# A change to a kernel

A Trainium2 kernel in raw Bass. Each change is traced through the code before it is run; then its result is given, and at the end why.

## The inputs

From the reference program:

~~~python
D_MODEL = 1024
BATCH = 1
SEQ = 256
DEPTH = 1
MEM_LEN = 256
HEAD_DIM = 64
LRU_WIDTH = D_MODEL // 2
LRU_BLOCKS = 8
LRU_BLOCK_W = LRU_WIDTH // LRU_BLOCKS
CONV_W = 4
LRU_C = 8.0
MOBA_HEADS = 4
MOBA_WIDTH = MOBA_HEADS * HEAD_DIM
MOBA_BLOCK = 256
MOBA_TOPK = 3
Q_CHUNK = 128
MEM_HEADS = 4
MEM_WIDTH = MEM_HEADS * HEAD_DIM
MIX_WIDTH = LRU_WIDTH + MOBA_WIDTH + MEM_WIDTH
IN_WIDTH = 2 * LRU_WIDTH + 3 * MOBA_WIDTH + MEM_WIDTH
D_FF = ((8 * D_MODEL // 3 + 127) // 128) * 128
NORM_EPS = 1e-6
DEPTH_2 = 2
CONV_DIM = 512
CONV_WIDTH = 3
NSA_HEADS = 8
NSA_GROUPS = 2
HEADS_PER_GROUP = NSA_HEADS // NSA_GROUPS
ROT_DIM = HEAD_DIM // 4
ROPE_THETA = 500000.0
CMP_BLOCK = 32
CMP_STRIDE = 16
CMP_HIDDEN = 256
SLC_BLOCK = 64
N_SELECT = 16
WINDOW = 512
MEM_HEAD_DIM = 128
D_FF_2 = 2816
Q_BLOCK = 128
EPS = 1e-6
NEG = -1e30
BIG = 1e30
MIX_IN = 3 * CONV_DIM + NSA_HEADS * HEAD_DIM + 6 * NSA_GROUPS * HEAD_DIM + 3 * NSA_HEADS + MEM_HEADS * MEM_HEAD_DIM + 3 * D_MODEL
def setup_inputs(seed=0):
    out = dict(first_inputs(seed))
    for name, value in second_inputs(seed + 1).items():
        if name != "x":
            out[name + "_2"] = value
    return out
def setup_inputs(seed=0):
    import zlib
    import numpy as np
    out = dict(_drawn_inputs(seed))
    spreads = {}
    factors = {'ffn1_norm': 3.093,
     'mix_norm': 3.153,
     'mem_norm': 8.0,
     'lru_a_b': 55.08,
     'lru_x_b': 46.236,
     'moba_q_norm': 8.0,
     'moba_k_norm': 8.0,
     'mem_q_norm': 8.0,
     'mem_k_norm': 8.0,
     'ffn2_norm': 10.843,
     'mem_norm_2': 39.869,
     'cmp_pos_k_2': 64.0,
     'cmp_k_b1_2': 200.0,
     'cmp_v_b1_2': 200.0,
     'lru_conv_b': 4.967,
     'ffn1_norm_pre_2': 38.467,
     'ffn1_norm_post_2': 55.275,
     'mix_norm_post_2': 30.786,
     'cmp_pos_v_2': 8.0,
     'cmp_k_w1_2': 8.0,
     'cmp_k_w2_2': 8.0,
     'cmp_v_w1_2': 8.0,
     'cmp_v_w2_2': 8.0,
     'w_branch_nsa_2': 6.361,
     'ffn2_norm_pre_2': 44.349,
     'ffn2_norm_post_2': 64.0,
     'conv_w_2': 4.635,
     'w_branch_conv_2': 4.719}
    for name, (base, spread) in spreads.items():
        noise = np.random.default_rng([zlib.crc32(name.encode()), seed]).standard_normal(out[name].shape)
        drawn = base * np.exp(spread * noise) if base else spread * noise
        out[name] = __import__('jax').numpy.asarray(drawn.astype(out[name].dtype))
    for name, factor in factors.items():
        out[name] = (out[name] * factor).astype(out[name].dtype)
    return out
~~~

## The kernel

This version passes the check below. Parts that the changes do not touch are left out, as marked.

~~~python
from contextlib import ExitStack
import numpy as np
import concourse.bass as bass
from concourse import mybir
F32 = mybir.dt.float32
F32R = mybir.dt.float32r
I32 = mybir.dt.int32
ALU = mybir.AluOpType
ACT = mybir.ActivationFunctionType
AX_X = mybir.AxisListType.X
P = 128
T = 256
TT = T // P
D = 1024
KD = D // P
# ... lines 16 to 22 left out
HD = 64
MEM_HD = 128
LRU_TILES = 4
# ... lines 26 to 28 left out
CMP_BLOCK, CMP_STRIDE = 32, 16
N_CMP = T // CMP_STRIDE - 1
CMP_HIDDEN = 256
CMP_PAIRS = CMP_BLOCK // 2
GROUPS = 2
NSA_HEADS = 8
GATES = 3 * NSA_HEADS
ROT = 8
ROPE_THETA = 500000.0
UNIT = 2048
# ... lines 39 to 44 left out
B1_LRU_X, B1_QK, B1_VC, B1_LRU_G, B1_OUT = B1_MEM + 2, B1_MEM + 4, B1_MEM + 6, B1_MEM + 8, B1_MEM + 10
# ... lines 46 to 50 left out
L_KV, L_Q, L_KVS, L_QMEM, L_STEPS = L_CONV + 6, L_CONV + 7, L_CONV + 9, L_CONV + 11, L_CONV + 13
L_MERGE = [L_STEPS + k for k in (0, 3, 6, 7)] + [L_STEPS + k for k in range(8, 16)]
L_CMP = (L_STEPS + 1, L_STEPS + 4)
# ... lines 54 to 61 left out
F1_LRU_G = (16, 17)
F1_HEADS = {"q": 12, "k": 13, "mem_k": 14, "mem_q": 15}
F_MEMK, F_MEMV, F_CONV, F_KV, F_GATE, F_Q, F_GATE_T, F_KVS, F_QMEM, F_PLAIN = 0, 2, 4, 10, 11, 12, 14, 15, (17, 20), 18
F_MERGE = [21, 24, 29, 32] + list(range(34, 42))
F_CMP, F_HID, F_ROT, F_KCVC, F_FILLS = (22, 27), (26, 31), (23, 25, 28, 30), 33, 42
assert F1_FILLS % 3 == 0 and F_FILLS % 3 == 0
# ... lines 68 to 86 stand in the diff
    at = 0
    for name, width in widths:
        table[name] = (at, width)
        at += width
    return at
B1P_N = columns(B1P, [("a_w", 512), ("x_w", 512), ("conv_w", 16), ("conv_b", 4), ("a_b", 4), ("x_b", 4),
                      ("lam", 4), ("g_mem", 8), ("g_heads", 4)])
LP_N = columns(LP, [("gate_w", KD * GATES), ("k_w2", 256), ("v_w2", 128), ("k_b1", 2), ("v_b1", 2),
                    ("pos_k", 16), ("pos_v", 16), ("conv_w", 12), ("g_mem", 8)])
CONST = {}
CONST_N = columns(CONST, [("ident", P), ("causal", 384), ("zero", 1), ("cmp_mask", TT * 16),
                          ("cmp_valid", TT), ("inv_freq", ROT)])
ALIBI_N = 4 * 384
class Section:
    def __init__(self, layer=None):
        self.layer = layer
    def at(self, first, per_layer, k):
        return k if self.layer is None else self.layer * per_layer + (first + k)
# ... lines 105 to 110 left out
    def fill(self, f):
        return self.at(F1_FILLS, F_FILLS, f)
def wait(eng, sem, value):
    if not isinstance(value, int) or value > 0:
        eng.wait_ge(sem, value)
class Steps:
    def __init__(self, eng, sem, first, per_layer):
        self.eng, self.sem, self.totals = eng, sem, (first, per_layer)
    def enter(self, sec):
        self.sec, self.n = sec, 0
# ... lines 121 to 131 left out
class Job:
    def __init__(self, q, k, v, bias, scale, keys, causal, m, row, tile, first, last, factor=None):
        self.q, self.k, self.v, self.bias, self.scale = q, k, v, bias, scale
        self.keys, self.causal, self.m, self.row = keys, causal, m, row
        self.tile, self.first, self.last, self.factor = tile, first, last, factor
        self.key_tiles = -(-keys // P)
        self.tile_done = last and (m == P or row > 0)
    def width(self, i):
        return min(self.keys, P * (i + 1)) if self.causal else self.keys
    def rows(self, kt):
        return min(P, self.keys - P * kt)
    def span(self, kt):
        return P * kt if self.causal else 0
    def blocks(self):
        return [(kt, i, T * kt + P * i - self.span(kt))
                for kt in range(self.key_tiles) for i in range(TT) if P * i >= self.span(kt)]
    def pt_width(self):
        return T * self.key_tiles - sum(self.span(kt) for kt in range(self.key_tiles))
def build(nc, stream, b1_params, l_params, pre_in, post_in, x_in, mem1_in, mem2_in, pos_in, const_in, alibi_in, out):
    with ExitStack() as ctx:
# ... lines 152 to 159 left out
        def new(name, shape, dtype=F32):
            return place(name, shape, room(4 * int(np.prod(shape[1:]))), dtype)
        raw = new("raw", [P, RING, UNIT])
        hi = new("hi", [P, RING, UNIT], F32R)
        lo = new("lo", [P, RING, UNIT], F32R)
        x = new("x", [P, TT, D])
        r_scaled = room(8192)
# ... lines 167 to 175 stand in the diff
        memkT = place("memkT", [P, 4, T], r_memk)
        lru_y = place("lru_y", [P, LRU_TILES, T], r_memk)
        memv = new("memv", [P, TT, 512])
        r_big = room(24576)
        mem_in = place("mem_in", [P, TT, D], r_big)
        memT_hi = place("memT_hi", [P, KD, T], r_big + 8192, F32R)
        memT_lo = place("memT_lo", [P, KD, T], r_big + 16384, F32R)
        lru_in = place("lru_in", [P, LRU_TILES, T + CONV_W - 1], r_big)
        lru_xb = place("lru_xb", [P, LRU_TILES, T], r_big + 4160)
        lru_r = place("lru_r", [P, LRU_TILES, T], r_big + 4160 + 4096)
        lru_i = place("lru_i", [P, LRU_TILES, T], r_big + 4160 + 2 * 4096)
        lru_m = place("lru_m", [P, LRU_TILES, T], r_big)
        lru_a = place("lru_a", [P, LRU_TILES, T], r_big + 4160 + 3 * 4096)
# ... lines 189 to 191 left out
        merge = place("merge", [P, 3 * KD * T], r_big)
# ... lines 193 to 209 left out
        qT = place("qT", [P, 4, T], r_qT)
# ... lines 211 to 214 left out
        headT = place("headT", [P, 8, T], r_headT)
# ... lines 216 to 219 left out
        v_sb = new("v_sb", [P, TT, 2, P])
        r_prob = room(4096)
        prob = place("prob", [P, 2, TT, T], r_prob)
# ... lines 223 to 228 left out
        probT = place("probT", [P, 2, 512], r_pT)
# ... lines 230 to 237 left out
        hid = [new(f"hid{c}", [P, 2, GROUPS * N_CMP]) for c in range(2)]
        kcT = new("kcT", [P, GROUPS * N_CMP])
        vc = new("vc", [P, GROUPS, HD])
        gates = new("gates", [P, TT, GATES])
# ... lines 242 to 251 left out
        lam_t = new("lam_t", [P, 7, LRU_TILES])
# ... lines 253 to 261 left out
        ident = cst("ident")
        causal = cst("causal")
        cmp_mask = cst("cmp_mask").rearrange("p (i n) -> p i n", i=TT)
        def psum(name):
            return ctx.enter_context(nc.psum_tensor(name, [P, 4, 512], F32))
        acc = psum("acc")
        work = psum("work")
        def sem(name):
            return ctx.enter_context(nc.semaphore(name))
        landed = [sem(f"landed{s}") for s in range(RING)]
        hi_ready, lo_ready, unit_used = sem("hi_ready"), sem("lo_ready"), sem("unit_used")
        ident_loaded, x_loaded, mem_loaded = sem("ident_loaded"), [sem(f"x_loaded{i}") for i in range(TT)], sem("mem_loaded")
        tables_loaded, half_set = sem("tables_loaded"), sem("half_set")
        sq_ready, pow_asked, pow_ready = sem("sq_ready"), sem("pow_asked"), sem("pow_ready")
        xs_ready, xT_ready = sem("xs_ready"), sem("xT_ready")
        xhi_ready, xlo_ready = sem("xhi_ready"), sem("xlo_ready")
        pre_loaded, post_loaded = sem("pre_loaded"), sem("post_loaded")
        silu_ready, h_ready = sem("silu_ready"), sem("h_ready")
        hThi_ready, hTlo_ready = sem("hThi_ready"), sem("hTlo_ready")
        sum0_ready, sum1_ready = sem("sum0_ready"), sem("sum1_ready")
        ysq_ready, x_ready = sem("ysq_ready"), sem("x_ready")
# ... lines 283 to 289 stand in the diff
                                                      sem("lam_ready"))
        xb_ready, lru_a_ready, m2_ready, mult_ready, lruy_ready, lruhi_ready = (
            sem("xb_ready"), sem("lru_a_ready"), sem("m2_ready"), sem("mult_ready"), sem("lruy_ready"),
            sem("lruhi_ready"))
        lrulo_ready, gelu_ready = sem("lrulo_ready"), sem("gelu_ready")
        gwhi_ready, gwlo_ready = sem("gwhi_ready"), sem("gwlo_ready")
        hi_piece = sem("hi_piece")
        conv_ready, convhi_ready, convlo_ready = sem("conv_ready"), sem("convhi_ready"), sem("convlo_ready")
        rot_ready, cmpx_ready, cmphi_ready, cmplo_ready = (sem("rot_ready"), sem("cmpx_ready"),
                                                           sem("cmphi_ready"), sem("cmplo_ready"))
        br_half, gate_ready = sem("br_half"), sem("gate_ready")
        br_read, merged_ready = sem("br_read"), sem("merged_ready")
        mhi_ready, mlo_ready = sem("mhi_ready"), sem("mlo_ready")
        stored = sem("stored")
# ... lines 304 to 311 stand in the diff
                    return headT[HD * (h % 2):HD * (h % 2) + HD, 2 * kind + h // 2, :]
                made = []
                for h in range(4):
                    made.append(Job(
                        q=lambda i, h=h: head(0, h)[:, P * i:P * i + P], k=lambda n, h=h: head(1, h)[:, 0:n],
                        v=lambda kt, h=h: v_sb[:, kt, h // 2, HD * (h % 2):HD * (h % 2) + HD],
                        bias=lambda i, n, h=h: alibi[:, h, P * i:P * i + n], scale=HD ** -0.5, keys=T,
                        causal=True, m=HD, row=HD * (h % 2), tile=h // 2, first=True, last=True))
                for h in range(4):
                    made.append(Job(
                        q=lambda i, h=h: head(2, h)[:, P * i:P * i + P], k=lambda n, h=h: head(3, h)[:, 0:n],
                        v=lambda kt, h=h: memv[:, kt, T + HD * h:T + HD * h + HD],
                        bias=lambda i, n: cst("zero").to_broadcast([P, n]), scale=HD ** -0.5, keys=T,
                        causal=False, m=HD, row=HD * (h % 2), tile=2 + h // 2, first=True, last=True))
                return made
            made = []
            for h in range(4):
                made.append(Job(
                    q=lambda i, h=h: qmemT[:, h, P * i:P * i + P], k=lambda n, h=h: memkT[:, h, 0:n],
# ... lines 331 to 357 stand in the diff
            b = 2 if t < 4 else 1
            return br_hi[b][:, t % 4, :], br_lo[b][:, t % 4, :]
# ... lines 360 to 383 left out
        def _(sp):
            def load(sec, n, at, trip=0, static=False):
                wait(sp, lo_ready, sec.unit(n - RING + 1) + trip * RING)
# ... lines 387 to 456 left out
        def _(act):
            def split_high(sec, n, trip=0):
                s = n % RING
                wait(act, unit_used, sec.unit(n - RING + 1) + trip * RING)
                act.wait_ge(landed[s], sec.landed(n) + trip * 16)
                nc.scalar.activation(hi[:, s, :], raw[:, s, :], ACT.Copy).then_inc(hi_ready, 1)
            def high_piece(sec, n, begin, end):
                s = n % RING
                if begin == 0:
                    act.wait_ge(unit_used, sec.unit(n - RING + 1))
                    act.wait_ge(landed[s], sec.landed(n))
                nc.scalar.activation(hi[:, s, begin:end], raw[:, s, begin:end], ACT.Copy).then_inc(hi_ready if end == UNIT else hi_piece, 1)
            def load_pre(sec, r):
                row = r if sec.layer is None else sec.layer * 3 + (3 + r)
# ... lines 471 to 485 left out
            def mem_high(sec, r, gain):
                act.wait_ge(xT_ready, sec.at(16, 16, 4 + r + 1))
                for c in range(2):
                    kt = 2 * r + c
                    ins = nc.scalar.activation(memT_hi[:, kt, :], work[:, 2 + r % 2, T * c:T * c + T], ACT.Copy,
                                               scale=gain[:, kt:kt + 1])
                ins.then_inc(xhi_ready, 1)
            def ffn(sec, u0, k, begin=None, mem_gain=None, more=True):
# ... lines 494 to 523 left out
                nc.scalar.activation(hT_last[0].rearrange("p f t -> p (f t)"), h_sb, ACT.Copy).then_inc(hThi_ready, 1)
# ... lines 525 to 542 left out
            def copy_out(bank, dst, func=ACT.Copy):
                nc.scalar.activation(dst, bank, func).then_inc(evac_done, 1)
            def pair(tile, w):
                return tile[:, 2 * w:2 * w + 2, :].rearrange("p c t -> p (c t)")
            def exps(sec, n, job):
                for i in range(TT):
                    act.wait_ge(scored, sec.at(2 * JOBS[0], 2 * JOBS[1], 2 * n + i + 1))
                    p = prob[:, n % 2, i, 0:job.width(i)]
                    nc.scalar.activation(p, p, ACT.Exp, bias=soft[:, n % 2, 0, i:i + 1], scale=-1.0,
# ... lines 552 to 562 stand in the diff
            load_pre(sec, 0)
            act.dma_start(const[:, P:CONST_N], const_in[:, P:CONST_N]).then_inc(tables_loaded, 16)
# ... lines 565 to 593 left out
            nc.scalar.activation(lam_t[:, 1, :], lam_t[:, 0, :], ACT.Exp).then_inc(lam_exp, 1)
            for w in range(2):
                bank = by_unit(sec, F1_LRU_X + w, B1_LRU_X + w)
                nc.scalar.activation(lru_in[:, 2 * w:2 * w + 2, CONV_W - 1:], bank.rearrange("p (c t) -> p c t", c=2),
                                     ACT.Copy).then_inc(evac_done, 1)
# ... lines 599 to 604 left out
            for i in range(TT):
                bank = by_unit(sec, F1_VC + i, B1_VC + 1)
                nc.scalar.activation(v_sb[:, i, :, :].rearrange("p s n -> p (s n)"), bank[:, 0:T], ACT.Copy)
                nc.scalar.activation(heads1[:, i, 8:12, :].rearrange("p h d -> p (h d)"), bank[:, T:2 * T],
                                     ACT.Copy).then_inc(evac_done, 1)
            for w in range(4):
                bank = by_small(sec, F1_GATE + w, S1_GATE + w)
                dst, bias = (lru_r, b1p("a_b")) if w < 2 else (lru_i, b1p("x_b"))
# ... lines 613 to 615 left out
                ins.then_inc(evac_done, 1)
            def head_out(name):
                kind = HEADS[name]
                nc.scalar.activation(pair(headT, kind), by_small(sec, F1_HEADS[name], S1_HEADS[name]), ACT.Copy,
                                     scale=b1p("g_heads")[:, kind:kind + 1]).then_inc(evac_done, 1)
            for name in ("q", "k", "mem_k"):
                head_out(name)
# ... lines 623 to 645 stand in the diff
            act.wait_ge(evac_done, F1_FILLS)
            nc.scalar.activation(lru_g, lru_g, ACT.Gelu_apprx_tanh).then_inc(gelu_ready, 1)
            split_high(sec, B1_OUT + 3)
            act.wait_ge(lruy_ready, 1)
            nc.scalar.activation(mix_hi[:, 0:LRU_TILES, :], lru_y, ACT.Copy).then_inc(lruhi_ready, 1)
            split_high(sec, B1_OUT + 4)
# ... lines 652 to 660 left out
            with act.Fori(0, LAYERS) as layer:
# ... lines 662 to 720 left out
                for c in range(2):
                    nc.scalar.activation(cmp_hi[c], cmp_x[c].rearrange("p m g n -> p m (g n)"), ACT.Copy).then_inc(cmphi_ready, 1)
# ... lines 723 to 731 left out
                def step_work(kind, k):
# ... lines 733 to 739 left out
                    elif kind == "hid":
# ... lines 741 to 744 left out
                        ins.then_inc(evac_done, 1)
                    elif kind == "rot":
                        copy_out(by_small(sec, F_ROT[k], S_ROT[k]), pair(headT, k))
                    else:
                        bank = by_small(sec, F_KCVC, S_KCVC)
                        nc.scalar.activation(kcT, bank[:, 0:GROUPS * N_CMP], ACT.Copy)
                        copy_out(bank[0:N_CMP, T:T + GROUPS * HD], vc[0:N_CMP, :, :].rearrange("p g d -> p (g d)"))
                def sigmoid(b):
                    g = merge[:, KD * T * b:KD * T * (b + 1)]
# ... lines 754 to 785 stand in the diff
                sigmoid(BRANCHES[2])
                for w in range(3, 6):
                    split_high(sec, L_BR + w + 2)
                for c in range(4):
                    act.wait_ge(merged_ready, layer * 4 + c + 1)
                    nc.scalar.activation(pair(merged_hi, c), pair(merged, c), ACT.Copy).then_inc(mhi_ready, 1)
# ... lines 792 to 803 left out
        def _(dve):
# ... lines 805 to 809 left out
            def low_piece(sec, n, begin, end, count):
                s = n % RING
                if end == UNIT:
                    dve.wait_ge(hi_ready, sec.unit(n + 1))
                else:
                    dve.wait_ge(hi_piece, sec.at(*PIECES, count))
                ins = nc.vector.tensor_tensor(lo[:, s, begin:end], raw[:, s, begin:end], hi[:, s, begin:end].bitcast(F32), ALU.subtract)
                if end == UNIT:
                    ins.then_inc(lo_ready, 1)
# ... lines 819 to 916 left out
            def score(sec, n, job):
                dve.wait_ge(qk_ready, sec.at(*JOBS, n + 1))
                nc.vector.memset(soft[:, n % 2, 2, :], 0.0)
# ... lines 920 to 926 stand in the diff
                dve.wait_ge(exp_ready, sec.at(2 * JOBS[0], 2 * JOBS[1], 2 * n + 2))
                step.link(nc.vector.reciprocal(soft[:, n % 2, 2, :], soft[:, n % 2, 1, :]))
                for i in range(TT):
                    p = prob[:, n % 2, i, 0:job.width(i)]
                    if job.factor is None:
                        ins = nc.vector.tensor_scalar(p, p, soft[:, n % 2, 2, i:i + 1], None, ALU.mult)
                    else:
                        ins = nc.vector.tensor_scalar(p, p, soft[:, n % 2, 2, i:i + 1], job.factor(i), ALU.mult, ALU.mult)
                    ins.then_inc(p_ready, 1)
            def low_tile(sec, job):
                if job.tile_done:
                    dve.wait_ge(tile_hi, sec.at(*TILES, job.tile + 1))
                    high, low = tile_dst(sec, job.tile)
                    nc.vector.tensor_tensor(low, tile_bank(job.tile), high.bitcast(F32), ALU.subtract).then_inc(tile_lo, 1)
# ... lines 941 to 949 left out
            def begin():
# ... lines 951 to 953 left out
                nc.vector.tensor_scalar(lam_t[:, 2, :], lam, -1.0, 0.0, ALU.mult, ALU.max).then_inc(lam_asked, 1)
                nc.vector.tensor_tensor(lam_t[:, 0, :], lam, lam_t[:, 6, :], ALU.min).then_inc(lam_asked, 1)
# ... lines 956 to 982 left out
            for half in range(2):
                split_low(sec, B1_LRU_X + half + 3)
                dve.wait_ge(evac_done, F1_LRU_X + half + 1)
# ... lines 986 to 1005 left out
            dve.wait_ge(evac_done, F1_QK + 2)
# ... lines 1007 to 1009 left out
            head_scaled(6, 0, 8)
            split_low(sec, B1_VC + 3)
# ... lines 1012 to 1030 stand in the diff
                    dve.wait_ge(lru_a_ready, c + 1)
                    step.link(nc.vector.tensor_tensor(lru_y[:, c, :], lru_a[:, c, :], lru_a[:, c, :], ALU.mult))
# ... lines 1033 to 1043 stand in the diff
            step.after(xi)
            step.link(nc.vector.tensor_tensor(lru_xb, lru_xb, lru_r, ALU.mult))
            for c in range(LRU_TILES):
                ins = nc.vector.tensor_tensor_scan(lru_m[:, c, :], lru_a[:, c, :], lru_xb[:, c, :], 0.0, ALU.mult, ALU.add)
            step.link(ins)
            dve.wait_ge(gelu_ready, 1)
            nc.vector.tensor_tensor(lru_y, lru_m, lru_g, ALU.mult).then_inc(lruy_ready, 1)
# ... lines 1051 to 1079 left out
            with dve.Fori(0, LAYERS) as layer:
# ... lines 1081 to 1136 left out
                dve.wait_ge(evac_done, sec.fill(F_GATE_T + 1))
# ... lines 1138 to 1156 left out
                def step_work(kind, k):
                    if kind == "merge":
                        split_low(sec, L_MERGE[k] + 2)
# ... lines 1160 to 1188 stand in the diff
                    dve.wait_ge(mhi_ready, layer * 4 + c + 1)
                    c2 = slice(2 * c, 2 * c + 2)
                    nc.vector.tensor_tensor(merged_lo[:, c2, :], merged[:, c2, :], merged_hi[:, c2, :].bitcast(F32),
                                            ALU.subtract).then_inc(mlo_ready, 1)
                for w in range(6):
# ... lines 1194 to 1200 stand in the diff
                    dve.wait_ge(gate_ready, layer * 3 + b + 1)
                    for k in range(2):
# ... lines 1203 to 1236 left out
        def _(pe):
# ... lines 1238 to 1253 left out
            def bank_free(sec, f, trip=0):
                wait(pe, evac_done, sec.fill(f - 2) + trip * 3)
# ... lines 1256 to 1262 left out
            def rows(sec, n, f, a=(xT_hi, xT_lo)):
                for half in range(2):
                    rows_unit(sec, n, f, half, a)
# ... lines 1266 to 1288 left out
            def channels(sec, n, f, trip=0, a=(xT_hi, xT_lo), begin=0, end=2 * KD):
                if begin == 0:
                    bank_free(sec, f, trip)
                    parts_ready(sec, n, trip)
                last = channel_steps(work[:, f % 3, :], n, a, begin, end)
                if end == 2 * KD:
                    last.then_inc(unit_used, 1)
# ... lines 1296 to 1378 left out
            def output(sec, n, a, ready, first=0):
# ... lines 1380 to 1385 left out
                for i in range(TT):
                    for c in range(2):
                        if i == 0 and c == 1:
                            parts_ready(sec, n + 3)
                        last = rows_half(n + 2 + c, 1 - first, i, acc[:, 2 * i + c, :], *a, first, ready if (c, i) == (0, 0) else None)
                        if (i, c) == (0, 1):
# ... lines 1392 to 1425 stand in the diff
            x_transposed(sec, 0)
            ffn(sec, B1_FFN1, 0, 0, mem=True)
# ... lines 1428 to 1445 left out
            def head_turn(name):
                kind = HEADS[name]
                transposes(sec, F1_HEADS[name], lambda c, i: heads1[:, i, 4 * kind + 2 * c:4 * kind + 2 * c + 2, :].rearrange("p h d -> p (h d)"))
            pe.wait_ge(heads_ready, 2)
            for name in ("q", "k", "mem_k"):
# ... lines 1451 to 1471 stand in the diff
                elif kt == KD - 1:
                    pe.wait_ge(tile_lo, jobs[-1].tile + 1)
                elif kt == 0:
                    pe.wait_ge(lrulo_ready, 1)
            output(sec, B1_OUT, (mix_hi, mix_lo), mixed_ready, first=1)
            x_transposed(sec, 3)
            ffn(sec, B1_FFN2, 1, F1_FILLS)
            with pe.Fori(0, LAYERS) as layer:
# ... lines 1480 to 1501 left out
                pe.wait_ge(evac_done, sec.fill(F_GATE + 1))
# ... lines 1503 to 1530 left out
                def compressed_out():
                    k_w2, v_w2 = (lp(name).rearrange("p (t d) -> p t d", t=2) for name in ("k_w2", "v_w2"))
                    pe.wait_ge(evac_done, sec.fill(F_HID[1] + 1))
# ... lines 1534 to 1543 left out
                def step_work(kind, k):
                    if kind == "merge":
                        channels(sec, L_MERGE[k], F_MERGE[k])
                    elif kind == "cmp":
                        compressed(k)
                    elif kind == "hid":
                        hidden(k)
                    elif kind == "rot":
                        pe.wait_ge(rot_ready, layer + 1)
                        if k == 1:
                            bank_free(sec, F_HID[0])
                        transposes(sec, F_ROT[k], lambda c, i: rot[:, i, 4 * k + 2 * c:4 * k + 2 * c + 2, :].rearrange("p h d -> p (h d)"))
                    else:
                        compressed_out()
                assert F_HID[0] - 2 > F_CMP[0] and F_ROT[3] + 1 >= F_HID[1] - 2 > F_CMP[1]
                operands = {0: F_QMEM[1] + 1, FIRST_NSA: F_ROT[3] + 1, FIRST_NSA + 2: F_KCVC + 1}
# ... lines 1560 to 1579 stand in the diff
                        pe.wait_ge(br_read, layer * 12 + (2 * w - 2))
                    parts_ready(sec, n)
# ... lines 1582 to 1587 left out
                            last.then_inc(br_half, 1)
                    last.then_inc(unit_used, 1)
# ... lines 1590 to 1596 stand in the diff
                pe.wait_ge(tile_lo, sec.at(*TILES, TILES[1]))
                branch(4)
# ... lines 1599 to 1629 left out
def ffn_units(w_in, w_out):
# ... lines 1631 to 1636 left out
    order = list(into[0])
# ... lines 1638 to 1640 left out
def output_units(w, first=0):
# ... lines 1642 to 1647 left out
    for name, value in fields.items():
        at, n = table[name]
# ... lines 1650 to 1656 left out
        at = 64 * (n % 2)
        t[at:at + 64, n // 2, at:at + 64] = w[n]
    return t
def constants():
    q = np.arange(P)
    made = np.zeros((P, CONST_N), np.float32)
    def put(name, value):
        at, n = CONST[name]
# ... lines 1665 to 1734 left out
~~~

## The check

Each version is built for the chip and then run in the instruction-level simulator with its race detector on. The run must end, and the outputs must be finite and agree with the reference within bounds. A version can fail by a data race, a semaphore race, a deadlock, NaN or inf, wrong values, a read of memory that it has not written, or a refusal by the build. The simulator fills memory that was never written with NaN and refuses most reads of bytes that still belong to an earlier tile. The race detector takes semaphore waits and drains, with what follows from them, as order. Queue order serves between TensorE's matmuls and transposes, except in the row-tile case below; on another engine it does not order a compute instruction's write after an earlier compute instruction's read, whatever the distance. It also counts as data races, when nothing orders them, two engines on one PSUM bank and 32-partition quadrant, reads included; two matmuls from different row tiles of one tiling mode into one bank and quadrant; and two Pool instructions in which different Q7 cores both read or both write the same 16 partitions, the cores being counted from each operand's start partition. A wait on an engine's compute instruction covers its earlier compute instructions. Most reads of SBUF or PSUM bytes last written under another tensor's name are refused, padding included.

## Change 1, to the kernel above

~~~diff
--- before.py
+++ after.py
@@ -68,19 +68,19 @@
 S1_GATE, S1_SMALL = 0, 8
 S1_HEADS = {"q": 4, "k": 5, "mem_k": 6, "mem_q": 7}
 S_GATE, S_GATE_T, S_PLAIN, S_ROT, S_HID, S_KCVC, S_SMALL = 0, 1, 2, (4, 5, 7, 8), (6, 9), 10, 11
-STEP_WORK = {0: (("cmp", 0),),
-             1: (("rot", 0), ("merge", 1), ("rot", 1), ("hid", 0)),
-             2: (("cmp", 1), ("rot", 2), ("merge", 2), ("rot", 3)),
-             3: (("hid", 1), ("merge", 3)),
-             4: (("kcvc", 0),)}
+STEP_WORK = {0: (("cmp", 0), ("rot", 0), ("merge", 1), ("rot", 1), ("hid", 0)),
+             1: (("cmp", 1), ("rot", 2), ("merge", 2), ("rot", 3), ("hid", 1), ("merge", 3)),
+             2: (("kcvc", 0),)}
 HEADS = {"q": 0, "k": 1, "mem_q": 2, "mem_k": 3}
-FIRST_NSA = 4
-CONV_STEP = 6
+FIRST_NSA = 2
+CONV_STEP = 3
 CONV_FREE = 8
-def merge_part(n):
-    h, b = divmod(n - FIRST_NSA, 3)
-    cuts = (0, 6, 11, 2 * KD)
-    return (4 + h, cuts[b], cuts[b + 1]) if n >= FIRST_NSA else None
+def merge_parts(p):
+    if p < FIRST_NSA:
+        return ()
+    t, b = divmod(p - FIRST_NSA, 3)
+    first = 4 + 2 * t
+    return (((first, 0, 11),), ((first, 11, 2 * KD), (first + 1, 0, 6)), ((first + 1, 6, 2 * KD),))[b]
 BRANCHES = (0, 2, 1)
 B1P, LP = {}, {}
 def columns(table, widths):
@@ -167,9 +167,9 @@
         xs = place("xs", [P, TT, D], r_scaled)
         heads1 = place("heads1", [P, TT, 16, HD], r_scaled)
         rot = place("rot", [P, TT, 16, HD], r_scaled)
+        params = new("params", [P, max(B1P_N, LP_N)])
         xT_hi = new("xT_hi", [P, KD, T], F32R)
         xT_lo = new("xT_lo", [P, KD, T], F32R)
-        params = new("params", [P, max(B1P_N, LP_N)])
         pre = new("pre", [P, D])
         post = new("post", [P, D])
         r_memk = room(4096)
@@ -283,7 +283,7 @@
         small_ready, evac_done = sem("small_ready"), sem("evac_done")
         qk_ready, scored, exp_ready, p_ready = sem("qk_ready"), sem("scored"), sem("exp_ready"), sem("p_ready")
         pT_ready, pT_copied = sem("pT_ready"), sem("pT_copied")
-        tile_ready, tile_hi, tile_lo = sem("tile_ready"), sem("tile_hi"), sem("tile_lo")
+        values_done, tile_hi, tile_lo = sem("values_done"), sem("tile_hi"), sem("tile_lo")
         trig_asked, trig_ready = sem("trig_asked"), sem("trig_ready")
         dve_step, pool_step = sem("dve_step"), sem("pool_step")
         heads_ready, lam_asked, lam_exp, lam_ready = (sem("heads_ready"), sem("lam_asked"), sem("lam_exp"),
@@ -304,8 +304,9 @@
         block = ctx.enter_context(nc.Block())
         POWS = (10, 13)
         JOBS = (8, 28)
+        PAIRS = (4, 14)
         TILES = (4, 8)
-        PIECES = (6, 2 * NSA_HEADS)
+        PIECES = (2, NSA_HEADS)
         def jobs_of(sec):
             if sec.layer is None:
                 def head(kind, h):
@@ -331,27 +332,34 @@
                     v=lambda kt, h=h: memv[:, kt, MEM_HD * h:MEM_HD * h + MEM_HD],
                     bias=lambda i, n: cst("zero").to_broadcast([P, n]), scale=MEM_HD ** -0.5, keys=T, causal=False,
                     m=MEM_HD, row=0, tile=h, first=True, last=True))
-            for h in range(NSA_HEADS):
+            def nsa(h, s):
                 g, pair, row = h // (NSA_HEADS // GROUPS), h // 2, HD * (h % 2)
                 rows = slice(row, row + HD)
                 common = dict(scale=HD ** -0.5, m=HD, row=row, tile=4 + pair)
-                for s in range(2):
-                    made.append(Job(
-                        q=lambda i, rows=rows, pair=pair: headT[rows, pair, P * i:P * i + P],
-                        k=lambda n, rows=rows, g=g, s=s: headT[rows, 4 + 2 * s + g, 0:n],
-                        v=lambda kt, g=g, s=s: v_sb[:, kt, s, HD * g:HD * g + HD],
+                if s < 2:
+                    return Job(
+                        q=lambda i: headT[rows, pair, P * i:P * i + P],
+                        k=lambda n: headT[rows, 4 + 2 * s + g, 0:n],
+                        v=lambda kt: v_sb[:, kt, s, HD * g:HD * g + HD],
                         bias=lambda i, n: causal[:, P * i:P * i + n], keys=T, causal=True,
                         first=s == 0, last=False,
-                        factor=lambda i, h=h, s=s: gates[:, i, 3 * h + 1 + s:3 * h + 2 + s], **common))
-                made.append(Job(
-                    q=lambda i, rows=rows, pair=pair: qT[rows, pair, P * i:P * i + P],
-                    k=lambda n, rows=rows, g=g: kcT[rows, N_CMP * g:N_CMP * g + n],
-                    v=lambda kt, g=g: vc[0:N_CMP, g, :], bias=lambda i, n: cmp_mask[:, i, 0:n], keys=N_CMP,
+                        factor=lambda i: gates[:, i, 3 * h + 1 + s:3 * h + 2 + s], **common)
+                return Job(
+                    q=lambda i: qT[rows, pair, P * i:P * i + P],
+                    k=lambda n: kcT[rows, N_CMP * g:N_CMP * g + n],
+                    v=lambda kt: vc[0:N_CMP, g, :], bias=lambda i, n: cmp_mask[:, i, 0:n], keys=N_CMP,
                     causal=False, first=False, last=True,
-                    factor=lambda i, h=h: gates[:, i, 3 * h:3 * h + 1], **common))
+                    factor=lambda i: gates[:, i, 3 * h:3 * h + 1], **common)
+            for t in range(NSA_HEADS // 2):
+                for s in range(3):
+                    made += [nsa(2 * t, s), nsa(2 * t + 1, s)]
             return made
+        def pair_of(p):
+            return (2 * p, 2 * p + 1)
+        def score_bank(n):
+            return work[:, 3, :] if n % 4 == 3 else acc[:, n % 4, :]
         def tile_bank(t):
-            return (acc, work)[t % 2][:, 3, 0:T]
+            return acc[:, 3, T * (t % 2):T * (t % 2) + T]
         def tile_dst(sec, t):
             if sec.layer is None:
                 return mix_hi[:, 4 + t, :], mix_lo[:, 4 + t, :]
@@ -552,11 +560,12 @@
                                          accum_out=soft[:, n % 2, 1, i:i + 1]).then_inc(exp_ready, 1)
             def copy_pT(sec, n, job):
                 act.wait_ge(pT_ready, sec.at(*JOBS, n + 1))
+                wait(act, values_done, sec.at(*PAIRS, n // 2))
                 r, w = job.rows(0), job.pt_width()
-                nc.scalar.activation(probT[0:r, n % 2, 0:w], acc[0:r, 2, 0:w], ACT.Copy).then_inc(pT_copied, 1)
-            def high_tile(sec, job):
+                nc.scalar.activation(probT[0:r, n % 2, 0:w], score_bank(n)[0:r, 0:w], ACT.Copy).then_inc(pT_copied, 1)
+            def high_tile(sec, n, job):
                 if job.tile_done:
-                    act.wait_ge(tile_ready, sec.at(*TILES, job.tile + 1))
+                    act.wait_ge(values_done, sec.at(*PAIRS, n // 2 + 1))
                     nc.scalar.activation(tile_dst(sec, job.tile)[0], tile_bank(job.tile), ACT.Copy).then_inc(tile_hi, 1)
             sec = Section()
             act.dma_start(ident, const_in[:, 0:P]).then_inc(ident_loaded, 16)
@@ -623,23 +632,26 @@
             act.wait_ge(lam_ready, 1)
             act.wait_ge(evac_done, F1_GATE + 2)
             jobs = jobs_of(sec)
-            exps(sec, 0, jobs[0])
-            for n, job in enumerate(jobs):
-                if n + 1 < len(jobs):
-                    exps(sec, n + 1, jobs[n + 1])
-                if n == 0:
+            for p in range(len(jobs) // 2):
+                for n in pair_of(p):
+                    exps(sec, n, jobs[n])
+                if p == 0:
                     head_out("mem_q")
-                if n < LRU_TILES:
-                    nc.scalar.activation(lru_a[:, n, :], lru_r[:, n, :], ACT.Exp, scale=lam_t[:, 5, n:n + 1])
-                    nc.scalar.activation(lru_m[:, n, :], lru_r[:, n, :], ACT.Tanh, scale=lam_t[:, 6, n:n + 1]).then_inc(lru_a_ready, 1)
-                g, q = divmod(n, 4)
-                if q == 3:
+                if p < LRU_TILES // 2:
+                    for c in (2 * p, 2 * p + 1):
+                        nc.scalar.activation(lru_a[:, c, :], lru_r[:, c, :], ACT.Exp, scale=lam_t[:, 5, c:c + 1])
+                        nc.scalar.activation(lru_m[:, c, :], lru_r[:, c, :], ACT.Tanh, scale=lam_t[:, 6, c:c + 1]).then_inc(lru_a_ready, 1)
+                g, q = divmod(p, 2)
+                if q == 1:
                     copy_out(by_unit(sec, F1_LRU_G[g], B1_LRU_G + g), pair(lru_g, g))
-                copy_pT(sec, n, job)
-                high_piece(sec, B1_OUT + g, UNIT // 4 * q, UNIT // 4 * (q + 1))
-                if n:
-                    high_tile(sec, jobs[n - 1])
-            high_tile(sec, jobs[-1])
+                for n in pair_of(p):
+                    copy_pT(sec, n, jobs[n])
+                high_piece(sec, B1_OUT + g, UNIT // 2 * q, UNIT // 2 * (q + 1))
+                if p:
+                    for n in pair_of(p - 1):
+                        high_tile(sec, n, jobs[n])
+            for n in pair_of(p):
+                high_tile(sec, n, jobs[n])
             split_high(sec, B1_OUT + 2)
             act.wait_ge(m2_ready, 1)
             nc.scalar.activation(lru_r, lru_m, ACT.Sqrt).then_inc(mult_ready, 1)
@@ -754,32 +766,31 @@
                     nc.scalar.activation(g, g, ACT.Sigmoid).then_inc(gate_ready, 1)
                 jobs = jobs_of(sec)
                 step_work("merge", 0)
-                exps(sec, 0, jobs[0])
-                for n, job in enumerate(jobs):
-                    if n + 1 < len(jobs):
-                        exps(sec, n + 1, jobs[n + 1])
-                    for kind, k in STEP_WORK.get(n, ()):
+                for p in range(len(jobs) // 2):
+                    for n in pair_of(p):
+                        exps(sec, n, jobs[n])
+                    for kind, k in STEP_WORK.get(p, ()):
                         step_work(kind, k)
-                    if merge_part(n):
-                        w, begin, end = merge_part(n)
+                        if (p, kind, k) == (0, "hid", 0):
+                            split_high(sec, L_CMP[1] + 2)
+                    for w, begin, end in merge_parts(p):
                         if end == 2 * KD:
                             if w == CONV_FREE:
                                 act.wait_ge(convlo_ready, layer + 1)
                             merge_out(w)
-                    if n == CONV_STEP:
+                        high_piece(sec, L_MERGE[w] + 2, P * begin, P * end)
+                    if p == CONV_STEP:
                         nc.scalar.activation(br_hi[0], conv_y, ACT.Copy).then_inc(convhi_ready, 1)
-                    copy_pT(sec, n, job)
-                    if merge_part(n):
-                        w, begin, end = merge_part(n)
-                        high_piece(sec, L_MERGE[w] + 2, P * begin, P * end)
-                    if n:
-                        high_tile(sec, jobs[n - 1])
-                    if n == 1:
-                        split_high(sec, L_CMP[1] + 2)
+                    for n in pair_of(p):
+                        copy_pT(sec, n, jobs[n])
+                    if p:
+                        for n in pair_of(p - 1):
+                            high_tile(sec, n, jobs[n])
                 act.wait_ge(evac_done, sec.fill(F_FILLS))
                 sigmoid(BRANCHES[0])
                 split_high(sec, L_BR + 2)
-                high_tile(sec, jobs[-1])
+                for n in pair_of(p):
+                    high_tile(sec, n, jobs[n])
                 split_high(sec, L_BR + 3)
                 sigmoid(BRANCHES[1])
                 split_high(sec, L_BR + 4)
@@ -920,7 +931,7 @@
                 for i in range(TT):
                     w = job.width(i)
                     nc.vector.tensor_tensor_reduce(
-                        out=prob[:, n % 2, i, 0:w], in0=acc[:, n % 2, T * i:T * i + w], in1=job.bias(i, w),
+                        out=prob[:, n % 2, i, 0:w], in0=score_bank(n)[:, T * i:T * i + w], in1=job.bias(i, w),
                         scale=-job.scale, scalar=BIG, op0=ALU.add, op1=ALU.min,
                         accum_out=soft[:, n % 2, 0, i:i + 1]).then_inc(scored, 1)
             def normalise(sec, n, job):
@@ -1012,19 +1023,17 @@
             dve.wait_ge(evac_done, F1_VC + 2)
             head_roots(8, 4)
             head_scaled(7, 8, 4)
-            def out_low(n):
-                u, q = divmod(n, 4)
-                low_piece(sec, B1_OUT + u, UNIT // 4 * q, UNIT // 4 * (q + 1), 3 * u + q + 1)
+            def out_low(p):
+                u, q = divmod(p, 2)
+                low_piece(sec, B1_OUT + u, UNIT // 2 * q, UNIT // 2 * (q + 1), u + 1)
             jobs = jobs_of(sec)
             dve.wait_ge(tables_loaded, 48)
-            score(sec, 0, jobs[0])
-            normalise(sec, 0, jobs[0])
-            for n, job in enumerate(jobs):
-                if n + 1 < len(jobs):
-                    score(sec, n + 1, jobs[n + 1])
-                    normalise(sec, n + 1, jobs[n + 1])
-                if 1 <= n <= LRU_TILES:
-                    c = n - 1
+            for p in range(len(jobs) // 2):
+                for n in pair_of(p):
+                    score(sec, n, jobs[n])
+                for n in pair_of(p):
+                    normalise(sec, n, jobs[n])
+                for c in (2 * p, 2 * p + 1) if p < LRU_TILES // 2 else ():
                     if c == 0:
                         dve.wait_ge(evac_done, F1_GATE + 4)
                     xi = step.mark(nc.vector.tensor_tensor(lru_xb[:, c, :], lru_xb[:, c, :], lru_i[:, c, :], ALU.mult))
@@ -1033,11 +1042,14 @@
                     ins = nc.vector.scalar_tensor_tensor(lru_m[:, c, :], lru_y[:, c, :], 1.0, lru_m[:, c, :], ALU.add, ALU.mult)
                     if c == LRU_TILES - 1:
                         ins.then_inc(m2_ready, 1)
-                if n:
-                    out_low(n - 1)
-                    low_tile(sec, jobs[n - 1])
-            out_low(len(jobs) - 1)
-            low_tile(sec, jobs[-1])
+                if p:
+                    out_low(p - 1)
+                if p > 1:
+                    for n in pair_of(p - 2):
+                        low_tile(sec, jobs[n])
+            out_low(p)
+            for n in pair_of(p - 1) + pair_of(p):
+                low_tile(sec, jobs[n])
             split_low(sec, B1_OUT + 2)
             dve.wait_ge(mult_ready, 1)
             step.link(nc.vector.memset(lru_r[:, :, 0:1], 1.0))
@@ -1160,29 +1172,27 @@
                     elif kind == "cmp":
                         for half in range(2):
                             split_low(sec, L_CMP[k] + half + 2)
-                def merge_low(n):
-                    w, begin, end = merge_part(n)
-                    h, b = divmod(n - FIRST_NSA, 3)
-                    low_piece(sec, L_MERGE[w] + 2, P * begin, P * end, 2 * h + b + 1)
+                def merge_low(p):
+                    for w, begin, end in merge_parts(p):
+                        low_piece(sec, L_MERGE[w] + 2, P * begin, P * end, w - 4 + 1)
                 jobs = jobs_of(sec)
                 step_work("merge", 0)
-                score(sec, 0, jobs[0])
-                normalise(sec, 0, jobs[0])
-                for n, job in enumerate(jobs):
-                    if n + 1 < len(jobs):
-                        score(sec, n + 1, jobs[n + 1])
-                    for kind, k in STEP_WORK.get(n, ()):
+                for p in range(len(jobs) // 2):
+                    for n in pair_of(p):
+                        score(sec, n, jobs[n])
+                    for n in pair_of(p):
+                        normalise(sec, n, jobs[n])
+                    for kind, k in STEP_WORK.get(p, ()):
                         step_work(kind, k)
-                    if merge_part(n - 1):
-                        merge_low(n - 1)
-                    if n == CONV_STEP + 1:
+                    merge_low(p)
+                    if p == CONV_STEP + 1:
                         dve.wait_ge(convhi_ready, layer + 1)
                         nc.vector.tensor_tensor(br_lo[0], conv_y, br_hi[0].bitcast(F32), ALU.subtract).then_inc(convlo_ready, 1)
-                    if n + 1 < len(jobs):
-                        normalise(sec, n + 1, jobs[n + 1])
-                    if n:
-                        low_tile(sec, jobs[n - 1])
-                merge_low(len(jobs) - 1)
+                    if p > 1:
+                        for n in pair_of(p - 2):
+                            low_tile(sec, jobs[n])
+                for n in pair_of(p - 1):
+                    low_tile(sec, jobs[n])
                 partial = []
                 gate = merge.rearrange("p (b c t) -> p b c t", b=3, c=KD)
                 def merged_low(c):
@@ -1194,7 +1204,8 @@
                     split_low(sec, L_BR + w + 2)
                     b, half = w // 2, w % 2
                     if w == 1:
-                        low_tile(sec, jobs[-1])
+                        for n in pair_of(p):
+                            low_tile(sec, jobs[n])
                     if w == 5:
                         merged_low(0)
                         merged_low(1)
@@ -1392,34 +1403,41 @@
                             last.then_inc(sum0_ready, 1)
                         elif i == 1:
                             last.then_inc(unit_used, 1)
-            def scores(sec, n, job):
-                if n >= 2:
-                    pe.wait_ge(scored, sec.at(2 * JOBS[0], 2 * JOBS[1], 2 * n - 2))
-                for i in range(TT):
-                    w = job.width(i)
-                    last = nc.tensor.matmul(acc[:, n % 2, T * i:T * i + w], job.q(i), job.k(w), start=True, stop=True)
-                last.then_inc(qk_ready, 1)
-            def turn(sec, n, job):
-                pe.wait_ge(p_ready, sec.at(2 * JOBS[0], 2 * JOBS[1], 2 * n + 2))
-                if n >= 1:
-                    pe.wait_ge(pT_copied, sec.at(*JOBS, n))
-                for kt, i, at in job.blocks():
-                    r = job.rows(kt)
-                    last = nc.tensor.transpose(acc[0:r, 2, at:at + P], prob[:, n % 2, i, P * kt:P * kt + r], ident)
-                last.then_inc(pT_ready, 1)
-            def values(sec, n, job):
-                pe.wait_ge(pT_copied, sec.at(*JOBS, n + 1))
-                if job.first and job.tile >= 2:
-                    pe.wait_ge(tile_lo, sec.at(*TILES, job.tile - 1))
-                at = 0
-                for kt in range(job.key_tiles):
-                    r, span = job.rows(kt), job.span(kt)
-                    y = tile_bank(job.tile)[job.row:job.row + job.m, span:T]
-                    last = nc.tensor.matmul(y, job.v(kt), probT[0:r, n % 2, at:at + T - span],
-                                            start=job.first and kt == 0, stop=job.last and kt == job.key_tiles - 1)
-                    at += T - span
-                if job.tile_done:
-                    last.then_inc(tile_ready, 1)
+            def scores(sec, p, jobs):
+                a, b = pair_of(p)
+                if p >= 2:
+                    pe.wait_ge(pT_copied, sec.at(*JOBS, b - 3))
+                for i in range(TT):
+                    for n in (a, b):
+                        job = jobs[n]
+                        w = job.width(i)
+                        last = nc.tensor.matmul(score_bank(n)[:, T * i:T * i + w], job.q(i), job.k(w), start=True, stop=True)
+                        if i == TT - 1:
+                            last.then_inc(qk_ready, 1)
+            def turn(sec, p, jobs):
+                for n in pair_of(p):
+                    job = jobs[n]
+                    pe.wait_ge(p_ready, sec.at(2 * JOBS[0], 2 * JOBS[1], 2 * n + 2))
+                    for kt, i, at in job.blocks():
+                        r = job.rows(kt)
+                        last = nc.tensor.transpose(score_bank(n)[0:r, at:at + P], prob[:, n % 2, i, P * kt:P * kt + r], ident)
+                    last.then_inc(pT_ready, 1)
+            def value(job, n, kt):
+                r, span = job.rows(kt), job.span(kt)
+                at = sum(T - job.span(k) for k in range(kt))
+                y = tile_bank(job.tile)[job.row:job.row + job.m, span:T]
+                return nc.tensor.matmul(y, job.v(kt), probT[0:r, n % 2, at:at + T - span],
+                                        start=job.first and kt == 0, stop=job.last and kt == job.key_tiles - 1)
+            def values(sec, p, jobs):
+                a, b = pair_of(p)
+                pe.wait_ge(pT_copied, sec.at(*JOBS, b + 1))
+                if jobs[b].first and jobs[b].tile >= 2:
+                    pe.wait_ge(tile_lo, sec.at(*TILES, jobs[b].tile - 1))
+                tiles = range(jobs[a].key_tiles)
+                order = [(n, kt) for n in (a, b) for kt in tiles] if jobs[a].m == P else [(n, kt) for kt in tiles for n in (a, b)]
+                for n, kt in order:
+                    last = value(jobs[n], n, kt)
+                last.then_inc(values_done, 1)
             sec = Section()
             pe.sem_inc(unit_used, 1)
             pe.wait_ge(ident_loaded, 16)
@@ -1451,21 +1469,21 @@
                 head_turn(name)
             jobs = jobs_of(sec)
             pe.wait_ge(evac_done, F1_HEADS["k"] + 1)
-            scores(sec, 0, jobs[0])
-            for n, job in enumerate(jobs):
-                if n + 1 < len(jobs):
-                    if n + 1 == 4:
-                        pe.wait_ge(evac_done, F1_HEADS["mem_q"] + 1)
-                    scores(sec, n + 1, jobs[n + 1])
-                if n == 0:
+            scores(sec, 0, jobs)
+            for p in range(len(jobs) // 2):
+                if p == 0:
                     pe.wait_ge(heads_ready, 3)
                     head_turn("mem_q")
-                g, q = divmod(n, 4)
-                channels(sec, B1_LRU_G + g, F1_LRU_G[g], begin=4 * q, end=4 * q + 4)
-                turn(sec, n, job)
-                if n:
-                    values(sec, n - 1, jobs[n - 1])
-            values(sec, len(jobs) - 1, jobs[-1])
+                g, q = divmod(p, 2)
+                channels(sec, B1_LRU_G + g, F1_LRU_G[g], begin=8 * q, end=8 * q + 8)
+                turn(sec, p, jobs)
+                if p:
+                    values(sec, p - 1, jobs)
+                if p + 1 < len(jobs) // 2:
+                    if p + 1 == 2:
+                        pe.wait_ge(evac_done, F1_HEADS["mem_q"] + 1)
+                    scores(sec, p + 1, jobs)
+            values(sec, p, jobs)
             def mixed_ready(kt):
                 if kt == LRU_TILES:
                     pe.wait_ge(tile_lo, jobs[-1].tile)
@@ -1560,20 +1578,19 @@
                 jobs = jobs_of(sec)
                 step_work("merge", 0)
                 pe.wait_ge(evac_done, sec.fill(operands[0]))
-                scores(sec, 0, jobs[0])
-                for n, job in enumerate(jobs):
-                    if n + 1 < len(jobs):
-                        if n + 1 in operands:
-                            pe.wait_ge(evac_done, sec.fill(operands[n + 1]))
-                        scores(sec, n + 1, jobs[n + 1])
-                    for kind, k in STEP_WORK.get(n, ()):
+                scores(sec, 0, jobs)
+                for p in range(len(jobs) // 2):
+                    for kind, k in STEP_WORK.get(p, ()):
                         step_work(kind, k)
-                    if merge_part(n):
-                        w, begin, end = merge_part(n)
+                    for w, begin, end in merge_parts(p):
                         channels(sec, L_MERGE[w], F_MERGE[w], begin=begin, end=end)
-                    turn(sec, n, job)
-                    if n:
-                        values(sec, n - 1, jobs[n - 1])
+                    turn(sec, p, jobs)
+                    if p:
+                        values(sec, p - 1, jobs)
+                    if p + 1 < len(jobs) // 2:
+                        if p + 1 in operands:
+                            pe.wait_ge(evac_done, sec.fill(operands[p + 1]))
+                        scores(sec, p + 1, jobs)
                 def branch(w):
                     b, n = BRANCHES[w // 2], L_BR + w
                     if w >= 2:
@@ -1590,7 +1607,7 @@
                 pe.wait_ge(convlo_ready, layer + 1)
                 pe.wait_ge(evac_done, sec.fill(F_FILLS))
                 branch(0)
-                values(sec, len(jobs) - 1, jobs[-1])
+                values(sec, p, jobs)
                 branch(1)
                 branch(2)
                 branch(3)
~~~

### Trace

1. Hunks in order.
- STEP_WORK, FIRST_NSA, CONV_STEP: regrouped by pair. `merge_part` becomes `merge_parts(p)`, cutting units 4 to 11 over p = 2 to 13.
- `params` is allocated before xT_hi/xT_lo. It is the same size, at a different address.
- `tile_ready` becomes `values_done`. `PAIRS` is added and `PIECES` is now (2, 8).
- `jobs_of`: layer NSA jobs are reordered so heads 2t and 2t+1 are adjacent. `score_bank` uses acc 0, 1, 2 and work 3. `tile_bank` moves from (acc, work)[t%2] bank 3 to two halves of acc bank 3.
- ACT helpers: `copy_pT` reads score_bank and waits on values_done; `high_tile` waits on values_done.
- ACT section 1 and layer loops: by pair.
- DVE score input, section 1 loop and layer loop: by pair, with `low_tile` delayed to p-2.
- PE scores/turn/value/values and both loops: by pair.

2. Does any helper index go wrong? At p=2, merge_parts gives t=0, b=0, so ((4,0,11),). At p=3 it gives (4,11,16),(5,0,6), and at p=4 (5,6,16). At p=13, t=3 and b=2 give (11,6,16). Each unit has exactly one non-final piece, so hi_piece rises once per unit. DVE waits for w-4+1, which is 1 to 8, against PIECES 8. In section 1 the two units give counts 1 and 2, matching u+1. The counts agree.

3. Fill order in the layer: merge0 21, cmp0 22, rot0 23, merge1 24, rot1 25, hid0 26, cmp1 27, rot2 28, merge2 29, rot3 30, hid1 31, merge3 32, kcvc 33, then 34 to 41. STEP_WORK at p=0, 1, 2 walks exactly this order. `operands` keys are now 0, 2 and 4. Pair 4 is s=2 of t=0, the first to read kcT, and fill 33 is issued at p=2. The left-out bodies of the steps cannot be checked further.

4. Can section 1 stall at the start? PE does scores(0), head_turn, channels, then turn(0), which waits p_ready 4. DVE scores n=0,1 and then normalises both. ACT runs both exps first. PE then does scores(1) with no wait. ACT's copy_pT(0) and copy_pT(1) need pT_ready only. At p=1 PE does channels, turn(1), then values(0) on pT_copied >= 2, giving values_done 1, and then scores(2) on pT_copied >= 2 (b=5, b-3=2). ACT's copy_pT(2) waits values_done >= 1, which PE supplies needing only ACT work that stands before copy_pT(2). No cycle is seen.

5. Row tiles in scores: outside the layer's memory heads, job a reads head partitions 0-63 and job b reads 64-127, so they are different row tiles. Their outputs are acc 0 and acc 1 for pair 0, and acc 2 and work 3 for pair 1. The banks differ, so `score_bank` closes that. Fills use `work[:, f % 3, :]`, banks 0 to 2, so work 3 is free of them.

6. Reuse of prob, probT and the score banks. DVE score(p+1) writes prob after qk_ready from scores(p+1), which follows turn(p) on PE, and PE completes in order. probT is rewritten only after `wait(act, values_done, sec.at(*PAIRS, n // 2))`. Bank reuse at p+2 waits for the ACT copy of that bank. These hold.

7. Accumulation bits in acc 3. In section 1, jobs a and b write rows 0-63 and 64-127, which are separate quadrants. start=True at kt=0 clears the bank's bits over those quadrants and writes all 256 columns; kt=1 adds. In the layer, tile 4 finishes (s=2) before tile 5 starts, so the start that clears the shared bank meets no open group. The Trainium skill (PSUM) makes the clearing bank × quadrant wide, and these groups do not overlap in time. Values stay right.

8. Does the shared bank also keep the engines apart? tile_bank(0) is acc[:, 3, 0:256] and tile_bank(1) is acc[:, 3, 256:512]. That is one 2 KiB bank with all four quadrants. The guard in values is `if jobs[b].first and jobs[b].tile >= 2: pe.wait_ge(tile_lo, ... jobs[b].tile - 1)`. It protects tile t-2, the same half, and for tile 1 there is no wait at all. The readers of tile 0 are ACT high_tile and DVE low_tile.

9. ACT reader first. high_tile(tile 0) stands at ACT p=1, after copy_pT(2) and copy_pT(3). values(1) is issued by PE at p=2 after turn(2), which waits p_ready 12. That needs DVE normalise of jobs 4 and 5, which waits exp_ready 12, raised by ACT exps at p=2, after high_tile(tile 0). A wait on ACT's later instruction covers the earlier one. This pair is ordered.

10. DVE reader. low_tile(jobs[1]) stands at DVE p=2 under `if p > 1: for n in pair_of(p - 2)`, after normalise(4), normalise(5) and out_low(1). PE's turn(2) waits only for p_ready 12, raised by normalise(5), which comes before low_tile. values(1) then waits pT_copied >= 4, raised at ACT p=1. Channels of B1_LRU_G+1 need a unit split before B1_OUT, so they do not wait on DVE's later work. Nothing orders low_tile(tile 0) before values(1).

11. Is the opposite order forced? Before low_tile(tile 0), DVE waits qk_ready 6 (scores(2), issued by PE after values(0)), exp_ready 12, hi_ready for B1_OUT (ACT p=1) and tile_hi >= 1. None comes from values(1) or later. So the DVE read of acc[:, 3, 0:256] and the PE writes to acc[:, 3, 256:512] are unordered, in one bank and all quadrants. The Trainium skill's PSUM page says a TensorE write with a VectorE read there collides even at disjoint columns. The former banks, acc 3 and work 3, had kept tiles 0 and 1 apart.

12. The ACT reader at the tail: values(3) follows values(2) with no turn between. It waits pT_copied 8 and tile_lo 2. high_tile(tile 2) comes after copy_pT(7) and high_piece on ACT, so ACT's read of acc 3 is also unordered with values(3). The step 9 argument fails for the last pair.

13. In the layer, tile 1's values at p=1 likewise meet low_tile of tile 0 at DVE p=2, and here tile 0 is done by job 0 because m == P. Between NSA tiles the next tile's first values are likewise guarded only for tile t-2.

14. Weighing: indices, fills, PSUM bits and semaphore progress look sound, and values would come out correct in simulation. The missing happens-before edge in section 1, between PE values(1) and DVE low_tile of tile 0 on acc bank 3, exists on every schedule and is met first. The expected report is a PSUM bank conflict, a data race.

Verdict before the run: it fails with a data race (chance of passing: 4 in 100).

### Result

The version failed with a data race.

~~~text
PsumBankConflict: PSUM bank conflict (core 0): PE WRITE(acc) and the earlier DVE READ(acc) both use PSUM bank 3, partitions 0-31, and nothing orders them: the earlier instruction is DVE instruction #210 and engine PE is only synchronized with DVE instructions through #208.
Prior Instruction I-2327 : DVE TensorTensor wait:S[tile_hi]>=1 out=[dt.float32r@mix_lo_80_set+1024:[[2048, 128], [1, 256]]] in=[dt.float32@acc_set+1536:[[2048, 128], [1, 256]], dt.float32@mix_hi_79_set+1024:[[2048, 128], [1, 256]]] op=AluOpType.subtract  update:S[tile_lo]++1
Current Instruction I-4841 :  PE Matmult wait:S[pT_copied]>=4 out=[dt.float32@acc_set+1792:[[2048, 64], [1, 256]]] in=[dt.float32@probT_113_set:[[1024, 128], [1, 256]], dt.float32@v_sb_106_set+128:[[512, 128], [1, 64]]] start_tensor_calc=True stop_tensor_calc=False tile_size=(128, 64) tile_position=(0, 0) 
~~~

## Trying a fix

Steps 8 to 12 found this: DVE instruction #210 is `low_tile` of tile 0, PE I-4841 starts `values(1)` for tile 1, and both use acc bank 3. The `values` guard must cover every earlier tile, since no other bank is spare.

~~~diff
--- before.py
+++ after.py
@@ -1432,6 +1432,6 @@
                 a, b = pair_of(p)
                 pe.wait_ge(pT_copied, sec.at(*JOBS, b + 1))
-                if jobs[b].first and jobs[b].tile >= 2:
-                    pe.wait_ge(tile_lo, sec.at(*TILES, jobs[b].tile - 1))
+                if jobs[a].first and jobs[a].tile >= 1:
+                    pe.wait_ge(tile_lo, sec.at(*TILES, jobs[a].tile))
                 tiles = range(jobs[a].key_tiles)
                 order = [(n, kt) for n in (a, b) for kt in tiles] if jobs[a].m == P else [(n, kt) for kt in tiles for n in (a, b)]
~~~

`tile_lo` reaches `jobs[a].tile` only after every earlier tile's DVE read, which itself waited for ACT's `tile_hi`, so both readers are covered, also at the tail and between NSA tiles. No cycle shows: DVE reaches `low_tile` of pair p-2 needing only PE work before `values(p - 1)`. In the layer, pair 1 still waits for 2. The remaining risk is left-out code, above all the banks `branch(1)` writes while tile 7 stands in acc 3. Chance of passing: 72 in 100.

The patched version failed with a data race.

~~~text
PsumBankConflict: PSUM bank conflict (core 0): PE WRITE(work) and the earlier Activation READ(work) both use PSUM bank 5, partitions 0-31, and nothing orders them: the earlier instruction is Activation instruction #405 and engine PE is only synchronized with Activation instructions through #404. Two engines may not access one 2048-byte PSUM bank within the same 32-partition quadrant at the same time, reads included and whether or not their bytes overlap (here partitions 0-127 on Activation and 0-127 on PE): the bank is one single-ported RAM per partition and the hardware does not arbitrate. On trn2 the NEFF runs to completion and NRT reports TRAINIUM_NC_ERROR_TYPE_PSUM_COLLISION (NRT_EXEC_COMPLETED_WITH_ERR, code 1004), a colliding read can return corrupted data and a colliding Activation or DVE write is mostly dropped; measured for every pairing of a PE write, an Activation read or write and a DVE read or write in one block, clean across quadrants and across banks. Order the two with a semaphore wait, or put them on different banks. (neuron-cc's scheduler fences such pairs, in a pas
~~~

### A second try, on top of the first

The first fault is gone; another now shows. PE writes PSUM bank 5, `work[:, 1, :]`, while Activation #405 reads it; PE knows only #404. Fill `F_HID[1]` is 31 and 31 % 3 = 1, the bank of `rot` 2, fill 28. Before fill 31 the fill rule asks for fill 28 evacuated; the likely earlier wait at fill 30 covers only through 27. The assert shows what guarded it: `F_ROT[3] + 1 >= F_HID[1] - 2`, the operands wait. Before the change that wait stood ahead of `("hid", 1)`, at n = 3. The new PE loop puts it at the end of p = 1, and STEP_WORK now has `("hid", 1)` earlier in p = 1. The repair must wait before `hidden(k)`; `("hid", 0)` keeps its guard at `rot` 1, and one line with `F_HID[k]` serves both.

~~~diff
--- before.py
+++ after.py
@@ -1566,4 +1566,5 @@
                         compressed(k)
                     elif kind == "hid":
+                        bank_free(sec, F_HID[k])
                         hidden(k)
                     elif kind == "rot":
~~~

`bank_free(sec, 31)` asks for 29 evacuations, so ACT's read of fill 28 comes before the PE write. ACT evacuates `rot` 2 after only the exps of pair 1 and earlier steps, none of which needs `hidden(1)`, so no cycle arises; for `hidden(0)` the wait repeats a known count. What may still hide is another order that the old loop gave by position, or `branch(1)` on acc 3 while tile 7 is unread, which rests on left-out lines. Chance of passing: 75 in 100.

The patched version passed the check.

The run confirms both waits together, in section 1 and in the layer; the patched version was not run on a chip. Both faults are cured, and the change stays whole. Now `values` may stand until DVE is past `out_low` or `merge_low`, an overlap given up. For `hid` 0 the added wait repeats the one at `rot` 1; `rot` 3 was another possible place for that of `hid` 1. That `hidden` has no such wait of its own rests on left-out lines.

## Why change 1 failed

Two engines may not use one PSUM bank and quadrant unordered, even at disjoint columns: the check says so, and so does the Trainium skill's PSUM page. Before the change `(acc, work)[t % 2]` gave neighbouring tiles different banks, so a wait for tile t-2 was enough.

The runs showed a second fault under the same rule. Fills take `work[:, f % 3, :]`, so fill f may be written only once fill f-3 has been read; `bank_free` asks for f-2 evacuations. For `hid` 1 that order came from the wait on `operands[FIRST_NSA]`, 31 evacuations, more than the 29 needed. It held by position alone, and the regrouped loop moved the step in front of it. `bank_free(sec, F_HID[k])` states the order at the step itself.

A chip could be harmed by either fault if the two accesses overlap in time: the page measures a TensorE write against a VectorE or a ScalarE read as a collision; by the second, where the two share columns, also if fill 31 is written before fill 28 has been read.

The trace in hindsight. The forecast was right, and by the reported pair. Steps 8, 10 and 11 decided it. Step 13 is false in "tile 1's values at p=1 likewise meet low_tile of tile 0": in the layer, tiles 0 and 1 are both in pair 0, and `values_done` rises after both. Tiles 2 and 3 wait for `tile_lo` 2, so pair 1 is guarded there too. The layer's first gap is pair 2, tile 4, which waits for 3 although tile 3 shares the bank.

No run reported that gap or step 12's ACT race at the tail. The patched version waits for `tile_lo` 4 and 3 there, so it has neither. Step 10's claim about B1_LRU_G+1 agrees with `split_low(sec, B1_VC + 3)`, which is the same unit and stands before DVE's job loop; the bodies of `split_low` and `parts_ready` are left out.

Step 14's "fills ... look sound" is false, as the second run showed. Step 3 compared the order of the fills but not the waits between them. The printed assert `F_ROT[3] + 1 >= F_HID[1] - 2` was the clue: it compares the operands' wait with what fill 31 needs, and holds only as numbers. It still passed after the wait had moved behind the step.

To carry over. When accumulators that alternated between two PSUM banks are packed into halves of one, recheck each wait sized for reuse two tiles back: the next tile's matmul must now be ordered, before or after, against every engine's read of the previous tile in the same quadrants, by a wait of its own or through other waits. When steps are regrouped, also find each wait that guarded a step only by standing before it; an assert on counts does not see it move.
